# A change to a kernel

A Trainium2 kernel in Tile. Each change is traced through the code before it is run; then its result is given, and at the end why.

## The inputs

From the reference program:

~~~python
D_MODEL = 1024
BATCH = 1
SEQ = 512
DEPTH = 1
CTX_LEN = 256
GRID_W = 64
GLA_HEADS = 4
GLA_DK = 128
GLA_DV = 256
GLA_RANK = 16
GLA_TAU = 16.0
GLA_CHUNK = 64
GLA_QK = GLA_HEADS * GLA_DK
GLA_V = GLA_HEADS * GLA_DV
RET_HEADS = 4
RET_DK = 128
RET_DV = 256
RET_CHUNK = 128
RET_QK = RET_HEADS * RET_DK
RET_V = RET_HEADS * RET_DV
ROPE_BASE = 10000.0
N_GROUPS = 4
EXPERTS_PER_GROUP = 8
N_EXPERTS = N_GROUPS * EXPERTS_PER_GROUP
TOP_K = 2
EXPERT_FF = 256
MOE_BLOCK = 128
NORM_EPS = 1e-6
IN_SPLITS = (GLA_QK, GLA_QK, GLA_V, GLA_V, GLA_RANK, GLA_RANK,
             RET_QK, RET_QK, RET_V, RET_V, D_MODEL, D_MODEL)
IN_WIDTH = sum(IN_SPLITS)
kernel_name = 'hybrid_gla_retention_hmoe_dit_block'
_drawn_inputs = setup_inputs
def setup_inputs(seed: int = 0) -> dict:
    key = jax.random.key(seed)
    ks = jax.random.split(key, 24)
    def nrm(k, shape, scale):
        return jax.random.normal(k, shape, jnp.float32) * scale
    D = D_MODEL
    return {
        'x': nrm(ks[0], (BATCH, SEQ, D), 1.0),
        'c': nrm(ks[1], (BATCH, D), 1.0),
        'ctx': nrm(ks[2], (BATCH, CTX_LEN, D), 1.0),
        'c_ctx': nrm(ks[3], (D,), 1.0),
        'w_ada': nrm(ks[4], (DEPTH, D, 6 * D), D ** -0.5),
        'b_ada': nrm(ks[5], (DEPTH, 6 * D), 0.02),
        'norm_mix': 1.0 + nrm(ks[6], (DEPTH, D), 0.05),
        'norm_ffn': 1.0 + nrm(ks[7], (DEPTH, D), 0.05),
        'w_in': nrm(ks[8], (DEPTH, D, IN_WIDTH), D ** -0.5),
        'gla_lr_w': nrm(ks[9], (DEPTH, 2, GLA_RANK, GLA_QK), GLA_RANK ** -0.5),
        'gla_lr_b': nrm(ks[10], (DEPTH, 2, GLA_QK), 0.1),
        'gla_norm': 1.0 + nrm(ks[11], (DEPTH, GLA_DV), 0.05),
        'w_branch_gla': nrm(ks[12], (DEPTH, GLA_V, D), GLA_V ** -0.5),
        'w_branch_ret': nrm(ks[13], (DEPTH, RET_V, D), RET_V ** -0.5),
        'w_out': nrm(ks[14], (DEPTH, D, D), D ** -0.5),
        'w_router_group': nrm(ks[15], (DEPTH, D, N_GROUPS), D ** -0.5),
        'b_router_group': nrm(ks[16], (DEPTH, N_GROUPS), 0.01),
        'w_router_expert': nrm(ks[17], (DEPTH, D, N_EXPERTS), D ** -0.5),
        'b_router_expert': nrm(ks[18], (DEPTH, N_EXPERTS), 0.01),
        'w_expert_gate': nrm(ks[19], (DEPTH, N_EXPERTS, D, EXPERT_FF), D ** -0.5),
        'w_expert_up': nrm(ks[20], (DEPTH, N_EXPERTS, D, EXPERT_FF), D ** -0.5),
        'w_expert_down': nrm(ks[21], (DEPTH, N_EXPERTS, EXPERT_FF, D), EXPERT_FF ** -0.5),
        'norm_final': 1.0 + nrm(ks[22], (D,), 0.05),
    }
def setup_inputs(seed=0):
    import zlib
    import numpy as np
    out = dict(_drawn_inputs(seed))
    spreads = {}
    factors = {'b_router_group': 5.789, 'b_router_expert': 2.854, 'gla_lr_b': 2.741}
    for name, (base, spread) in spreads.items():
        noise = np.random.default_rng([zlib.crc32(name.encode()), seed]).standard_normal(out[name].shape)
        drawn = base * np.exp(spread * noise) if base else spread * noise
        out[name] = __import__('jax').numpy.asarray(drawn.astype(out[name].dtype))
    for name, factor in factors.items():
        out[name] = (out[name] * factor).astype(out[name].dtype)
    return out
~~~

## The kernel

This version passes the check below. Parts that the changes do not touch are left out, as marked.

~~~python
import math
from contextlib import ExitStack, nullcontext
from functools import partial
import numpy as np
import concourse.bass as bass
import concourse.tile as tile
from concourse import mybir
from concourse._compat import with_exitstack
F32 = mybir.dt.float32
F32R = mybir.dt.float32r
I32 = mybir.dt.int32
U8 = mybir.dt.uint8
U32 = mybir.dt.uint32
AF = mybir.ActivationFunctionType
OP = mybir.AluOpType
PSUM = bass.MemoryType.PSUM
D = 1024
T = 512
TC = 256
NK = 8
H = 4
DK = 128
DV = 256
EPS = 1e-6
TAU = 16.0
RSQ = DK ** -0.5
LEVELS = (64, 32, 16, 8, 4, 2, 1)
C_GQ, C_GK, C_GV, C_GG = 0, 512, 1024, 2048
C_LR, C_RQ, C_RK, C_RV, C_RG, C_MG, C_MR = 3072, 3104, 3616, 4128, 5152, 6176, 7200
V_C, V_CC, V_NM, V_NF, V_BA, V_GN, V_LB, V_N = 0, 8, 16, 24, 32, 80, 82, 90
K_ID, K_DM, K_QF, K_QB, K_KD, K_CO, K_SI, K_TR, K_N = 0, 128, 640, 1152, 1664, 1688, 2200, 2712, 2840
N4 = 24
N2 = 24
N1 = 9
NR = 9
NY = 4
NS = 3
NE = 9
NR = 5
SM = 4
SB = 3
def constants():
    k = np.zeros((128, K_N), np.float32)
    p = np.arange(128)
    k[:, K_ID:K_ID + 128] = np.eye(128)
    hh = np.arange(H, dtype=np.float64)
    lf, lb = np.log1p(-2.0 ** (-5.0 - hh)), np.log1p(-2.0 ** (-5.5 - hh))
    s, t = p[:, None].astype(np.float64), p[None, :].astype(np.float64)
    for h in range(H):
        k[:, K_DM + 128 * h:K_DM + 128 * (h + 1)] = RSQ * np.where(
            s <= t, np.exp(np.minimum((t - s) * lf[h], 0)), np.exp(np.minimum((s - t) * lb[h], 0)))
        k[:, K_QF + 128 * h:K_QF + 128 * (h + 1)] = np.exp((t + 1) * lf[h])
        k[:, K_QB + 128 * h:K_QB + 128 * (h + 1)] = np.exp((128 - t) * lb[h])
        k[:, K_KD + h] = RSQ * np.exp((127 - p) * lf[h])
        k[:, K_KD + 4 + h] = RSQ * np.exp(p * lb[h])
        k[:, K_KD + 8 + h] = RSQ * np.exp((255 - p) * lf[h])
        k[:, K_KD + 12 + h] = RSQ * np.exp((128 + p) * lb[h])
    inv = (np.float32(10000.0) ** (-np.arange(32, dtype=np.float32) / np.float32(32))).astype(np.float32)
    tt = np.arange(T)
    for i, pos in enumerate((tt // 64, tt % 64)):
        ang = pos.astype(np.float32)[:, None] * inv[None, :]
        co, si = np.cos(ang), np.sin(ang)
        for c in range(4):
            r = slice(128 * c, 128 * (c + 1))
            b = 128 * c + 64 * i
            k[:, K_CO + b:K_CO + b + 64] = np.concatenate([co[r], co[r]], 1)
            k[:, K_SI + b:K_SI + b + 64] = np.concatenate([-si[r], si[r]], 1)
    k[:, K_TR:K_TR + 128] = (p[:, None] < p[None, :])
    m = np.zeros((128, len(LEVELS), 128), np.float32)
    for i, L in enumerate(LEVELS):
        m[:, i] = (p[:, None] // (2 * L) == p[None, :] // (2 * L)) & (p[:, None] // L != p[None, :] // L)
    sm = np.ones((128, T), np.float32)
    sm[:, ::128] = 0
    return k, m.reshape(128, -1), sm
LGF = [float(math.exp(128 * math.log1p(-2.0 ** (-5.0 - h)))) for h in range(H)]
LGB = [float(math.exp(128 * math.log1p(-2.0 ** (-5.5 - h)))) for h in range(H)]
@with_exitstack
def kernel_body(ctx: ExitStack, tc: tile.TileContext, io, dbg=None):
    nc = tc.nc
    dbg = dbg or {}
    sb = ctx.enter_context(tc.tile_pool(name="sb", bufs=1))
    ps = ctx.enter_context(tc.tile_pool(name="ps", bufs=1, space=PSUM))
    dram = ctx.enter_context(tc.tile_pool(name="dram", bufs=1, space=bass.MemoryType.DRAM))
    st_x, st_w = ExitStack(), ExitStack()
    px = st_x.enter_context(tc.tile_pool(name="px", bufs=1, side="right", reuse_waits="tile"))
    pw = st_w.enter_context(tc.tile_pool(name="pw", bufs=1, reuse_waits="tile"))
    def t4(shape, name, dt=F32):
        return sb.tile(shape, dt, name=name, tag="s4", bufs=N4)
    def t2(shape, name, dt=F32):
        return pw.tile(shape, dt, name=name, tag="s2", bufs=N2)
    def t1(shape, name, dt=F32):
        return pw.tile(shape, dt, name=name, tag="s1", bufs=N1)
    def small(n, name, bufs=4):
        return sb.tile([128, n], F32, name=name, bufs=bufs)
    def pj(shape=(128, 512)):
        return ps.tile(list(shape), F32, name="pj", bufs=4)
    def sc(shape=(128, 512)):
        return ps.tile(list(shape), F32, name="sc", bufs=4)
    def rsqrt(var, n, name, eng, half=False, plus=None):
        v, y, a = small(n, name + "v"), small(n, name + "y"), small(n, name + "a")
        if plus is None:
            nc.vector.tensor_scalar(v, var, EPS, None, op0=OP.add)
        else:
            nc.vector.scalar_tensor_tensor(v, var, EPS, plus, op0=OP.add, op1=OP.add)
        nc.vector.tensor_scalar(y.bitcast(I32), v.bitcast(I32), -0.5, float(0x5f3759df), op0=OP.mult, op1=OP.add)
        eng.tensor_scalar(v, v, -0.5, None, op0=OP.mult)
        for _ in range(3):
            if n == 1 and eng is nc.vector:
                eng.scalar_tensor_tensor(a, y, y, v, op0=OP.mult, op1=OP.mult)
            else:
                eng.tensor_mul(a, y, y)
                eng.tensor_mul(a, a, v)
            if eng is nc.vector:
                eng.scalar_tensor_tensor(y, a, 1.5, y, op0=OP.add, op1=OP.mult)
            else:
                eng.tensor_scalar(a, a, 1.5, None, op0=OP.add)
                eng.tensor_mul(y, y, a)
        if half:
            eng.tensor_scalar(y, y, 0.5, None, op0=OP.mult)
        return y
    vecs = t1([V_N, 128], "vecs")
    for name, at, n in (("c", V_C, 8), ("c_ctx", V_CC, 8), ("norm_mix", V_NM, 8), ("norm_ffn", V_NF, 8),
                        ("b_ada", V_BA, 48), ("gla_norm", V_GN, 2), ("gla_lr_b", V_LB, 8)):
        src = io[name]
        nc.sync.dma_start(vecs[at:at + n], bass.AP(tensor=src.tensor, offset=src.offset, ap=[[128, n], [1, 128]]))
    idt = sb.tile([128, 128], F32, name="idt")
# ... lines 127 to 132 left out
    def load_ada(col):
        t = t4([128, NK, 128], "wada")
        nc.sync.dma_start(t, io["w_ada"][0].rearrange("(k p) c -> p k c", p=128)[:, :, col:col + 128])
        return t
# ... lines 137 to 139 left out
    def const(a, n, name, f):
        t = f([128, n], name)
        nc.scalar.dma_start(t, io["k_consts"][:, a:a + n])
        return t
    kd = sb.tile([128, 24], F32, name="kd")
    nc.scalar.dma_start(kd, io["k_consts"][:, K_KD:K_KD + 24])
    tri = sb.tile([128, 128], F32, name="tri")
    nc.scalar.dma_start(tri, io["k_consts"][:, K_TR:K_TR + 128])
    ones = sb.tile([128, 128], F32, name="ones")
# ... lines 149 to 160 left out
    dmat = const(K_DM, 512, "dmat", lambda sh, n: px.tile(sh, F32, name=n))
# ... lines 162 to 165 left out
    vT = sb.tile([128, V_N], F32, name="vT")
    nc.vector.tensor_copy(vT, vp[:, :V_N])
    scT = sb.tile([128, 2, 8], F32, name="scT")
    nc.scalar.activation(scT.rearrange("p a k -> p (a k)"), vT[:, V_C:V_C + 16], AF.Silu)
    bsc = sb.tile([128, 8], F32, name="bsc")
    nc.vector.tensor_scalar(bsc, vT[:, V_BA + 8:V_BA + 16], 1.0, None, op0=OP.add)
    ss = sb.tile([128, 6], F32, name="ss")
# ... lines 173 to 183 left out
    for j in range(NK):
# ... lines 185 to 191 left out
        row = sb.tile([2, 2, 128], F32, name="adarow", bufs=2)
# ... lines 193 to 200 left out
        for b, n, dh, dl in ((0, 4, xh, xl), (1, 2, ch, cl)):
            per = 8 // n
            if j % per == 0:
                if b:
                    xt[b] = t4([128, per, n * 128], "xh1", F32R), t4([128, per, n * 128], "xl1", F32R)
                else:
                    xt[b] = tuple(px.tile([128, per, n * 128], F32R, name=f"x{a}0_{j}") for a in "hl")
# ... lines 208 to 217 left out
    items = []
    def wsrc(src, r0, r1, c0, c1):
        return src[r0:r1, c0:c1].rearrange("(k p) c -> p k c", p=128)
    P3 = ((0, 0), (1, 0), (0, 1))
    def mm_tok(accs, w, a, first):
        wh, wl = w
        for out, (th, tl), sl, start in accs:
            for k in range(4):
                kk = 4 * a + k
                for n, (xi, wi) in enumerate(P3):
                    x = (th, tl)[xi][kk][:, sl]
                    nc.tensor.matmul(out, x, (wh, wl)[wi][:, k], start=(start and first and k == 0 and n == 0),
                                     stop=(a == 1 and k == 3 and n == 2), skip_group_check=True)
    def mm_feat(accs, w, a, first):
        wh, wl = w
        for out, (th, tl), f, start in accs:
            for k in range(4):
                kk = 4 * a + k
                for n, (xi, wi) in enumerate(P3):
                    nc.tensor.matmul(out, (wh, wl)[wi][:, k, 128 * f:128 * (f + 1)], (th, tl)[xi][kk],
                                     start=(start and first and k == 0 and n == 0),
                                     stop=(a == 1 and k == 3 and n == 2), skip_group_check=True)
    XL, XC = (xh, xl), (ch, cl)
    w_in = io["w_in"][0]
    def tok_block(src, col, X, with_ctx, done):
        st = {}
        def run(a, w):
            if a == 0:
                st["b"] = [pj((128, 2, 256)) for _ in range(3 if with_ctx else 2)]
            b = st["b"]
            accs = [(b[i // 2][:, i % 2], X, slice(128 * i, 128 * (i + 1)), i % 2 == 0) for i in range(4)]
            if with_ctx:
                accs += [(b[2][:, i], XC, slice(128 * i, 128 * (i + 1)), i == 0) for i in range(2)]
            mm_tok(accs, w, a, a == 0)
            if a == 1:
                done(*b)
        for a in range(2):
            items.append((wsrc(src, 512 * a, 512 * a + 512, col, col + 256), partial(run, a)))
    def feat_block(src, col, X, with_ctx, done):
        st = {}
        def run(a, w):
            if a == 0:
                st["b"] = [pj() for _ in range(3 if with_ctx else 2)]
            b = st["b"]
            accs = [(b[f], X, f, True) for f in range(2)]
            if with_ctx:
                accs += [(b[2][:, 256 * f:256 * (f + 1)], XC, f, f == 0) for f in range(2)]
            mm_feat(accs, w, a, a == 0)
            if a == 1:
                done(*b)
        for a in range(2):
            items.append((wsrc(src, 512 * a, 512 * a + 512, col, col + 256), partial(run, a)))
# ... lines 270 to 274 left out
    lrT = px.tile([64, T + TC], F32, name="lrT")
    for X, at, n in ((XL, 0, T), (XC, T, TC)):
# ... lines 277 to 282 left out
    Q, KK, KC, V, VC, G = {}, {}, {}, {}, {}, {}
    OG = {}
    gens = []
    B = {}
    def gates(pr):
        held, last = [], None
# ... lines 289 to 313 left out
    def gate_out(h):
        for b in range(2):
            th = t2([128, 2, 256], "th")
            g = G[h][:, 2 * b:2 * b + 2]
            nc.scalar.activation(th, g, AF.Tanh, scale=0.5)
            nc.gpsimd.tensor_mul(th, th, g)
            nc.gpsimd.tensor_add(g, g, th)
    def gla_head(h):
# ... lines 322 to 342 left out
        S = [t2([128, 2, 256], "S")]
# ... lines 344 to 383 left out
        A = t2([128, 4, 128], "A")
# ... lines 385 to 436 left out
    def ret_head(h):
# ... lines 438 to 445 left out
        S = [t2([128, 2, 256], "S")]
# ... lines 447 to 478 left out
        A = t2([128, 4, 128], "A")
# ... lines 480 to 488 left out
        mv = sb.tile([128, 4, 2], F32, name="mv", bufs=2)
        for c in range(4):
# ... lines 491 to 494 left out
            bn = sb.tile([128, 6], F32, name="bn", bufs=2)
# ... lines 496 to 508 left out
    def keep_v(h):
        def done(p0, p1, p2):
            V[h] = t4([128, 4, 256], "v")
            nc.scalar.copy(V[h][:, 0:2], p0)
            nc.scalar.copy(V[h][:, 2:4], p1)
            VC[h] = t2([128, 2, 256], "vc")
            nc.scalar.copy(VC[h], p2)
        return done
    def keep_g(h, gen):
        def done(p0, p1):
            G[h] = t4([128, 4, 256], "g")
            nc.scalar.copy(G[h][:, 0:2], p0)
            nc.scalar.copy(G[h][:, 2:4], p1)
            gens.append(gen(h % 4))
            if h == 1:
                gens.append(gates(1))
        return done
    def keep_gk(h):
        def done(p0, p1, p2):
            for i, p in enumerate((p0, p1)):
                KK[h + i] = t2([128, T], "k")
                nc.scalar.copy(KK[h + i], p)
                KC[h + i] = t1([128, TC], "kc")
                nc.scalar.copy(KC[h + i], p2[:, 256 * i:256 * (i + 1)])
        return done
    def keep_gq(h):
        def done(p0, p1):
            for i, p in enumerate((p0, p1)):
                Q[h + i] = t2([128, T], "q")
                nc.scalar.activation(Q[h + i], p, AF.Copy, scale=RSQ)
        return done
# ... lines 540 to 571 left out
    ada_b = [t4([128, D], f"adab{g}") for g in range(4)]
    def late_ada():
# ... lines 574 to 595 left out
        nc.sync.dma_start(nfb, bass.AP(tensor=io["norm_ffn"].tensor, offset=io["norm_ffn"].offset, ap=[[0, 128], [1, D]]))
        nc.vector.scalar_tensor_tensor(ada_b[2], ada_b[2], 1.0, nfb, op0=OP.add, op1=OP.mult)
# ... lines 598 to 603 left out
        col = sb.tile([128, 2, 8], F32, name="col")
# ... lines 605 to 616 left out
    hres = [None] * 4
    def transpose_out(h):
        for f in range(2):
# ... lines 620 to 624 left out
            if h < 4:
                gn = vT[:, V_GN + f:V_GN + f + 1]
                nc.scalar.activation(o[:, 0], p, AF.Copy, scale=gn)
                nc.vector.scalar_tensor_tensor(o[:, 1], p, gn, o[:, 0], op0=OP.mult, op1=OP.subtract)
            else:
                nc.scalar.copy(o[:, 0], p)
                nc.vector.tensor_sub(o[:, 1], p, o[:, 0])
            oT[2 * h + f] = o
        OG.pop(h)
    def keep_m(j):
        def done(p0, p1):
            for f, p in enumerate((p0, p1)):
                SG[2 * j + f] = t2([128, T], "sg")
                nc.scalar.activation(SG[2 * j + f], p, AF.Tanh, scale=0.5)
        return done
    def merge(br, j):
        def done(p0, p1):
            for f, p in enumerate((p0, p1)):
                i = 2 * j + f
                g = SG.pop(i)
                nc.vector.scalar_tensor_tensor(g, g, 1.0, p, op0=OP.add, op1=OP.mult)
                if br == 0:
                    Y1[i] = g
                else:
                    nc.gpsimd.tensor_add(g, g, Y1.pop(i))
                    yh[i], yl[i] = t2([128, T], "yh", F32R), t2([128, T], "yl", F32R)
                    nc.scalar.copy(yh[i], g)
                    nc.vector.tensor_sub(yl[i], g, yh[i])
        return done
    class Branch:
        def __init__(self, br, part):
            self.br, self.part = br, part
        def __getitem__(self, k):
            h = 4 * self.br + k // 2
            if 2 * h not in oT:
                transpose_out(h)
            return oT[8 * self.br + k][:, self.part]
    for br, (cm, wb) in enumerate(((C_MG, "w_branch_gla"), (C_MR, "w_branch_ret"))):
        for j in range(4):
            feat_block(w_in, cm + 256 * j, XL, False, keep_m(j))
        for j in range(4):
            feat_block(io[wb][0], 256 * j, (Branch(br, 0), Branch(br, 1)), False, merge(br, j))
    xf_d = dram.tile([T, D], F32, name="xf_d")
    ys_d = dram.tile([2 * T + 128, D], F32, name="ys_d")
    wr = sb.tile([128, NK, 40], F32, name="wr")
    rb = sb.tile([128, 40], F32, name="rb")
    nc.gpsimd.memset(wr[:, :, 4:8], 0.0)
    nc.gpsimd.memset(rb[:, 4:8], -3.0e38)
    nc.scalar.dma_start(wr[:, :, 0:4], io["w_router_group"][0].rearrange("(k p) c -> p k c", p=128))
    nc.scalar.dma_start(wr[:, :, 8:], io["w_router_expert"][0].rearrange("(k p) c -> p k c", p=128))
    for name, c0, c1 in (("b_router_group", 0, 4), ("b_router_expert", 8, 40)):
        nc.scalar.dma_start(rb[:, c0:c1], bass.AP(tensor=io[name].tensor, offset=io[name].offset,
                                                  ap=[[0, 128], [1, c1 - c0]]))
    def iota(shape, name, pattern, base=0, mult=0):
        t = sb.tile(shape, F32, name=name)
        nc.gpsimd.iota(t, pattern=pattern, base=base, channel_multiplier=mult, allow_small_or_imprecise_dtypes=True)
        return t
    iot = iota([128, 128], "iot", [[1, 128]])
    tok1 = iota([128, 4, 1], "tok1", [[128, 4], [0, 1]], mult=1)
    blk = iota([128, 9], "blk", [[128, 9]])
    oh = sb.tile([128, 4, 2, 32], F32, name="oh")
    wk = sb.tile([128, 4, 2], F32, name="wk")
    pre = sb.tile([128, 4, 32], F32, name="pre")
    tot = sb.tile([128, 32], F32, name="tot")
    cpos = sb.tile([128, 4, 2], F32, name="cpos")
    lg = sb.tile([128, 4, 40], F32, name="lg")
    mg = sb.tile([128, 4, 8], F32, name="mg")
    me = sb.tile([128, 4, 8], F32, name="me")
    os_ = sb.tile([128, 4, 32], F32, name="os")
    X = mybir.AxisListType.X
    starts = sb.tile([128, 33], F32, name="starts")
    nc.gpsimd.memset(starts[:, 0:1], 0.0)
    SS, CN, last = {}, [], {}
    def add_rows(i, cs, p, w):
        r = hres[i]
        nc.vector.tensor_mul(w, p, ada_b[0][:, cs])
        nc.vector.tensor_add(r[:, cs], r[:, cs], w)
    def squares(i, n, w):
        if n == 0:
            SS[i] = small(2, "hss", 4)
        nc.scalar.activation(w, hres[i][:, 512 * n:512 * (n + 1)], AF.Square, scale=1.0 / 32.0,
                             accum_out=SS[i][:, n:n + 1])
    def route_rows(i):
        r, ss, xf = hres[i], SS.pop(i), t4([128, D], "xf")
        hT = t4([128, NK, 128], "hT")
        pl = sc((128, 40))
# ... lines 711 to 729 left out
        gi, ei = (sb.tile([128, 8], U32, name=n, bufs=2) for n in ("gi", "ei"))
# ... lines 731 to 747 left out
    def gate_weights():
        ge, gw, e2, z = (sb.tile([128, 4] + sh, F32, name=n) for n, sh in (("ge", [4]), ("gw", []), ("e2", []), ("z", [])))
        nc.vector.tensor_sub(ge, lg[:, :, 0:4], mg[:, :, 0:1].to_broadcast([128, 4, 4]))
        nc.scalar.activation(ge, ge, AF.Exp)
        nc.vector.tensor_sub(e2, me[:, :, 1], me[:, :, 0])
        nc.scalar.activation(e2, e2, AF.Exp)
        nc.vector.tensor_reduce(gw, ge, axis=X, op=OP.add)
        nc.vector.scalar_tensor_tensor(z, e2, 1.0, gw, op0=OP.add, op1=OP.mult)
        nc.vector.reciprocal(wk[:, :, 0], z)
        nc.vector.tensor_mul(wk[:, :, 1], wk[:, :, 0], e2)
    wo = {}
    def out_stream(j):
        def done(p0, p1):
            w = t4([128, 4, 256], "rsd")
            for i in range(4):
                add_rows(i, slice(256 * j, 256 * (j + 1)), (p0, p1)[i // 2][:, i % 2], w[:, i])
            if j == 1:
                for b in range(2):
                    w = t4([128, 2, 512], "sqj")
                    for i in (2 * b, 2 * b + 1):
                        squares(i, 0, w[:, i % 2])
        tok_block(io["w_out"][0], 256 * j, (yh, yl), False, done)
    def out_tiles(j, a, w):
        wo[j, a] = w
        if (j, a) != (3, 1):
            return
        for i in range(4):
            p = pj()
            for c in range(2):
                for b in range(2):
                    mm_tok([(p[:, 256 * c:256 * (c + 1)], (yh, yl), slice(128 * i, 128 * (i + 1)), c == 0)],
                           wo[2 + c, b], b, b == 0)
                if c == 0 and i:
                    route_rows(i - 1)
            w = t4([128, 2, 512], "rsd")
            add_rows(i, slice(512, 1024), p, w[:, 0])
            squares(i, 1, w[:, 1])
        route_rows(3)
        wo.clear()
    n_wo = len(items)
    for j in range(2):
        out_stream(j)
    for j in range(2, 4):
        for a in range(2):
            items.append((wsrc(io["w_out"][0], 512 * a, 512 * a + 512, 256 * j, 256 * j + 256), partial(out_tiles, j, a)))
    n_pre = len(items)
    XS = []
    tokI = sb.tile([128, 8], I32, name="tokI")
    ctl = sb.tile([1, 64], I32, name="ctl")
    def sort_tokens():
        cn = CN[0]
        nc.vector.tensor_tensor_scan(starts[:, 1:], ones[:, :32], cn[:, 4], 0.0, OP.mult, OP.add)
        a, b = t4([128, 4, 32], "sta"), t4([128, 4, 2, 32], "stb")
        nc.vector.tensor_add(a, cn[:, 0:4], starts[:, None, 0:32].to_broadcast([128, 4, 32]))
        nc.vector.tensor_mul(b, a[:, :, None, :].to_broadcast([128, 4, 2, 32]), oh)
        nc.vector.tensor_reduce(cpos, b, axis=X, op=OP.add)
        cp = cpos.rearrange("p i k -> p (i k)")
        ge = sb.tile([128, 8, 9], F32, name="cge")
        nc.vector.tensor_tensor(ge, cp[:, :, None].to_broadcast([128, 8, 9]), blk[:, None, :].to_broadcast([128, 8, 9]),
                                OP.is_ge)
        oj = sb.tile([128, 8, 8], F32R, name="oj")
        sm = sb.tile([128, 8], F32, name="sm")
        nc.vector.tensor_reduce(sm, ge[:, :, 1:9], axis=X, op=OP.add)
        nc.gpsimd.tensor_sub(oj, ge[:, :, 0:8], ge[:, :, 1:9])
        nc.vector.scalar_tensor_tensor(sm, sm, -128.0, cp, op0=OP.mult, op1=OP.add)
        nc.gpsimd.tensor_mul(oj.rearrange("p (i k) j -> p i k j", k=2), oj.rearrange("p (i k) j -> p i k j", k=2),
                             tok1[:, :, :, None].to_broadcast([128, 4, 2, 8]))
        tab = sc((128, 8))
        P = t4([128, 8, 128], "P", F32R)
        for m in range(8):
            nc.vector.tensor_scalar(P[:, m], iot, sm[:, m:m + 1], None, op0=OP.is_equal)
            nc.tensor.matmul(tab, P[:, m], oj[:, m], start=(m == 0), stop=(m == 7))
        last["tok"] = nc.vector.tensor_copy(tokI, tab)
        nc.gpsimd.memset(XS[0][:, :, 1024:], 0.0)
        for j in range(4):
            fetch(j)
        nc.scalar.copy(ctl[:, 0:32], starts[0:1, 0:32])
        nc.scalar.copy(ctl[:, 32:64], cn[0:1, 4])
        nc.scalar.copy(pre, cn[:, 0:4])
        nc.scalar.copy(tot, cn[:, 4])
    XG = []
    def fetch(j):
        XG.append(y4(j))
        gather(XG[j], tokI[:, j:j + 1], T)
    fl = sb.tile([128, 3, 32], F32, name="fl")
    cum = sb.tile([128, 96], F32, name="cum")
    bno = sb.tile([128, 1], F32, name="bno")
    nc.gpsimd.memset(bno, 0.0)
    pcol = iota([128, 1], "pcol", [[0, 1]], mult=1)
    rowI = sb.tile([128, 8], I32, name="rowI")
    def overflow():
        nc.vector.tensor_tensor(fl, tot[:, None, :].to_broadcast([128, 3, 32]), blk[:, 1:4, None].to_broadcast([128, 3, 32]),
                                OP.is_gt)
        nc.vector.tensor_tensor_scan(cum, ones[:, :96], fl.rearrange("p l e -> p (l e)"), 0.0, OP.mult, OP.add)
        n = sb.tile([1, 1], I32, name="extra")
        nc.vector.tensor_copy(n, cum[0:1, 95:96])
        return nc.values_load(n, min_val=0, max_val=7)
    EX = {}
    def sorted_block(j):
        if j == 0:
            EX[0] = {"x": xe(0)}
        for b in range(2):
            p = sc((128, 4, 128))
            for k in range(4):
                kk = 4 * b + k
                nc.tensor.transpose(p[:, k], XG[j][:, 128 * kk:128 * (kk + 1)], ident)
            o = XS[0][:, 4 * b:4 * b + 4, 128 * j:128 * (j + 1)]
            if j == 0:
                h, l = EX[0]["x"]
                bs = slice(4 * b, 4 * b + 4)
                nc.scalar.copy(h[:, bs], p)
                nc.vector.tensor_sub(l[:, bs], p, h[:, bs])
            if b:
                nc.vector.tensor_copy(o, p)
            else:
                nc.scalar.copy(o, p)
        if j < 4:
            fetch(j + 4)
    IOff = bass.IndirectOffsetOnAxis
    def gather(buf, idx, rows, src=None):
        return nc.gpsimd.indirect_dma_start(out=buf, out_offset=None, in_=xf_d if src is None else src,
                                            in_offset=IOff(ap=idx, axis=0), bounds_check=rows - 1, oob_is_err=False)
    ACT, DVE, STE = mybir.EngineType.Activation, mybir.EngineType.DVE, mybir.EngineType.Pool
    STQ = nc.gpsimd
    PM = []
    def after(eng):
        return tc.issue_after(last[eng].ins) if eng in last else nullcontext()
    RING = {}
    def ring(kind, n, size, make):
        r = RING.setdefault(kind, [])
        if n < size:
            r.append(make())
        return r[n % size]
    def m1k(name, n, dt=F32):
        return ring(name, n, 2, lambda: PM[0].tile([128, 256], dt, name=name, tag="m1", bufs=6))
    def pm4(name, dt=F32):
        return PM[0].tile([128, D], dt, name=name, tag="m4", bufs=NR + 8)
    def y4(n):
        return ring("y", n, 4, lambda: pm4("y"))
    def xe(e):
        return tuple(ring(n, e, 2, lambda: pm4(n, F32R)).rearrange("p (k t) -> p k t", t=128) for n in ("xeh", "xel"))
    def take(e):
        with after(ACT), after(DVE):
            s = nc.values_load(ctl[0:1, e:e + 1], engines=[ACT, DVE], min_val=0, max_val=1024)
        x = XS[0][:, :, bass.ds(s, 128)]
        h, l = xe(e)
        last[ACT] = nc.scalar.copy(h, x)
        last[DVE] = nc.vector.tensor_sub(l, x, h)
        EX[e] = {"x": (h, l)}
    def gate_up(e, a, u, w):
        st = EX[e]
        if a == 0 and u == 0:
            st["gu"] = pj((128, 2, 256))
        for k in range(4):
            kk = 4 * a + k
            for n, (xi, wi) in enumerate(P3):
                nc.tensor.matmul(st["gu"][:, u], st["x"][xi][:, kk], w[wi][:, k],
                                 start=(a == 0 and u == 0 and k == 0 and n == 0), stop=(a == 1 and k == 3 and n == 2),
                                 skip_group_check=True)
        if a == 1 and u == 0 and e + 1 < 32:
            take(e + 1)
        if a == 1 and u == 1:
            hid = m1k("hid", e)
            nc.scalar.activation(hid, st["gu"][:, 0], AF.Silu)
            nc.vector.tensor_mul(hid, hid, st["gu"][:, 1])
            st["hid"] = hid
            if e == 0:
                hidden(0)
    def hidden(e):
        st = EX[e]
        p = sc((128, 2, 128))
        for k in range(2):
            nc.tensor.transpose(p[:, k], st["hid"][:, 128 * k:128 * (k + 1)], ident)
        hh, hl = (m1k(n, e, F32R).rearrange("p (k t) -> p k t", t=128) for n in ("hh", "hl"))
        nc.scalar.copy(hh, p)
        nc.vector.tensor_sub(hl, p, hh)
        st["h"] = hh, hl
    def down_proj(e, n2, w):
        st = EX[e]
        if n2 == 0:
            st["y"] = y4(8 + e)
        p = pj()
        for k in range(2):
            for n, (xi, wi) in enumerate(P3):
                nc.tensor.matmul(p, st["h"][xi][:, k], w[wi][:, k], start=(k == 0 and n == 0),
                                 stop=(k == 1 and n == 2))
        if n2 == 0 and e + 1 < 32:
            hidden(e + 1)
        if n2 == 0:
            nc.scalar.copy(st["y"][:, 0:512], p)
        else:
            nc.vector.tensor_copy(st["y"][:, 512:], p)
        if n2 == 1:
            if e:
                store(e - 1)
            if e == 31:
                store(e)
    def store(e):
        with after(STE):
            s = nc.values_load(ctl[0:1, e:e + 1], engines=[STE], min_val=0, max_val=1024)
            c = nc.values_load(ctl[0:1, 32 + e:33 + e], engines=[STE], min_val=0, max_val=512)
        sts = []
        for q in range(4):
            d = STQ.dma_start(ys_d[bass.ds(s + 32 * q, 32)], EX[e]["y"][32 * q:32 * q + 32], cond=c > 32 * q)
            for o in sts:
                tc.declare_no_dep(d.ins, o.ins, reason="rows of other slots")
            sts.append(d)
        last[STE] = sts[-1]
        del EX[e]
    for e in range(33):
        if e < 32:
            for a in range(2):
                for u, name in enumerate(("w_expert_gate", "w_expert_up")):
                    items.append((wsrc(io[name][0, e], 512 * a, 512 * a + 512, 0, 256), partial(gate_up, e, a, u)))
        if e:
            for n2 in range(2):
                items.append((wsrc(io["w_expert_down"][0, e - 1], 0, 256, 512 * n2, 512 * n2 + 512),
                              partial(down_proj, e - 1, n2)))
    raws, staged = {}, {}
    state = {"loaded": 0, "split": 0}
    ada = late_ada()
    gens.append(gates(0))
    def load(n):
        src = items[n][0]
        if n < n_pre:
            raw = t4([128, src.shape[1], src.shape[2]], "raw")
        else:
            m = n - n_pre
            raw = ring("raw", m, NE + NR, lambda: t4([128, D], "raw") if m < NE else pm4("raw"))
            raw = raw.rearrange("p (k c) -> p k c", k=src.shape[1])
        nc.sync.dma_start(raw, src)
        raws[n] = raw
    def split_h(n):
        raw = raws[n]
        parts = []
        for a in range(2):
            if n_wo + 4 <= n < n_pre:
                t = pwo[0].tile(list(raw.shape), F32R, name=f"wo{n - n_wo}{a}")
            elif n < n_pre:
                t = t4(list(raw.shape), "wh" if a == 0 else "wl", F32R)
            else:
                t = ring("wh" if a == 0 else "wl", n - n_pre, SM + 1, lambda: t4([128, D], "wh" if a == 0 else "wl", F32R))
                t = t.rearrange("p (k c) -> p k c", k=raw.shape[1])
            parts.append(t)
        nc.scalar.copy(parts[0], raw)
        staged[n] = tuple(parts)
    def split_l(n):
        h, l = staged[n]
        eng = nc.gpsimd if n > n_pre + SB and (n - n_pre) % 6 == 2 else nc.vector
        return eng.tensor_sub(l, raws.pop(n), h)
    def split(n):
        split_h(n)
        split_l(n)
    pwo, st_o = [], ExitStack()
    def upto(key, n, f):
        while state[key] <= min(n, len(items) - 1):
            f(state[key])
            state[key] += 1
    def pump(steps):
        while steps and gens:
            try:
                next(gens[0])
                steps -= 1
            except StopIteration:
                gens.pop(0)
    n_mr = n_wo - 8
    for i in range(-2, len(items)):
        if i == len(items) - 60:
            nc.vector.tensor_copy(rowI, cpos.rearrange("p i k -> p (i k)"))
        if i == len(items) - 8:
            extra = overflow()
        if i == len(items) - 60:
            nfin = t4([128, D], "nfin")
            nc.scalar.dma_start(nfin, bass.AP(tensor=io["norm_final"].tensor, offset=io["norm_final"].offset,
                                              ap=[[0, 128], [1, D]]))
        if i == n_mr:
            st_x.close()
            pwo.append(st_o.enter_context(tc.tile_pool(name="pwo", bufs=1, side="right", reuse_waits="tile")))
        if i == n_wo - 4:
            for j in range(4):
                hres[j] = t4([128, D], "hres")
                nc.scalar.dma_start(hres[j], io["x"][0, 128 * j:128 * (j + 1)])
        if i < n_pre:
            upto("loaded", min(i + 4 if i < n_wo else i + 5, n_pre - 1), load)
            upto("split", min(i + 2 if i < n_wo else i + 3, n_pre - 1), split)
            if i >= n_wo:
                upto("loaded", n_pre + NE - 1, load)
        if i == n_pre:
            st_o.close()
            XS.append(ctx.enter_context(tc.tile_pool(name="pxs", bufs=1, side="right", reuse_waits="tile")).tile(
                [128, NK, 1152], F32, name="XS"))
            st_w.close()
            PM.append(ctx.enter_context(tc.tile_pool(name="pm", bufs=1, reuse_waits="tile")))
            upto("loaded", i + NE + NR - 1, load)
            with tc.issue_after(last["route"].ins):
                for n in range(i, i + SB):
                    split_h(n)
            sort_tokens()
            with tc.issue_after(last["tok"].ins):
                for n in range(i, i + SB):
                    first = split_l(n)
                gate_weights()
            state["split"] = i + SB
            with tc.issue_after(first.ins):
                sorted_block(0)
        if i >= n_pre:
            upto("split", i + SM, split)
            upto("loaded", i + NE + NR + SM, load)
        if i >= 0:
            items[i][1](staged.pop(i))
            if i == n_pre:
                for j in range(1, 4):
                    sorted_block(j)
            elif i == n_pre + 1:
                for j in range(4, 8):
                    sorted_block(j)
            if i < n_pre:
                pump(3)
                if i >= 12:
                    next(ada, None)
    with tc.For_i(0, extra, 1) as b:
        nc.vector.tensor_scalar(bno, bno, 1.0, None, op0=OP.add)
        big, v = (t4([128, 3, 32], n) for n in ("big", "bigv"))
        nc.vector.scalar_tensor_tensor(big, cum.rearrange("p (l e) -> p l e", l=3), bno, fl, op0=OP.is_equal, op1=OP.mult)
        oe, ol = sb.tile([128, 1], F32, name="oe"), sb.tile([128, 1], F32, name="ol")
        nc.vector.tensor_mul(v, big, iot[:, None, 0:32].to_broadcast([128, 3, 32]))
        nc.vector.tensor_reduce(oe, v.rearrange("p l e -> p (l e)"), axis=X, op=OP.add)
        nc.vector.tensor_mul(v, big, blk[:, 1:4, None].to_broadcast([128, 3, 32]))
        nc.vector.tensor_reduce(ol, v.rearrange("p l e -> p (l e)"), axis=X, op=OP.add)
        orw = sb.tile([128, 1], F32, name="orw")
        nc.vector.tensor_mul(v, big, starts[:, None, 0:32].to_broadcast([128, 3, 32]))
        nc.vector.tensor_reduce(orw, v.rearrange("p l e -> p (l e)"), axis=X, op=OP.add)
        nc.vector.scalar_tensor_tensor(orw, ol, pcol, orw, op0=OP.add, op1=OP.add)
        octl = sb.tile([1, 1], I32, name="octl")
        nc.vector.tensor_copy(octl, oe[0:1])
        e = nc.values_load(octl, min_val=0, max_val=31)
        lp, mk = (sb.tile([128, 8], F32, name=n) for n in ("olp", "omk"))
        ohe = t4([128, 4, 2, 32], "ohe")
        nc.vector.tensor_mul(ohe, oh, pre[:, :, None, :].to_broadcast([128, 4, 2, 32]))
        nc.vector.tensor_reduce(lp, ohe.rearrange("p i k e -> p (i k) e"), axis=X, op=OP.add)
        nc.vector.tensor_scalar(lp, lp, ol, None, op0=OP.subtract)
        me1 = t4([128, 32], "me1")
        nc.vector.tensor_scalar(me1, iot[:, 0:32], oe, None, op0=OP.is_equal)
        nc.vector.tensor_mul(ohe, oh, me1[:, None, None, :].to_broadcast([128, 4, 2, 32]))
        nc.vector.tensor_reduce(mk, ohe.rearrange("p i k e -> p (i k) e"), axis=X, op=OP.add)
        nc.vector.scalar_tensor_tensor(mk, lp, 0.0, mk, op0=OP.is_ge, op1=OP.mult)
        nc.vector.scalar_tensor_tensor(mk, lp, 128.0, mk, op0=OP.is_lt, op1=OP.mult)
        ot1 = sb.tile([128, 4, 2], F32, name="ot1")
        nc.vector.scalar_tensor_tensor(ot1, mk.rearrange("p (i k) -> p i k", k=2), 1.0,
                                       tok1.to_broadcast([128, 4, 2]), op0=OP.mult, op1=OP.mult)
        nc.vector.tensor_add(ot1, ot1, mk.rearrange("p (i k) -> p i k", k=2))
        tb = sc((128, 1))
        P = t4([128, 8, 128], "P")
# ... lines 1101 to 1103 left out
        off, ov = sb.tile([128, 1], F32, name="off"), sb.tile([128, 1], F32, name="ov")
        oi, orow = sb.tile([128, 1], I32, name="oi"), sb.tile([128, 1], I32, name="orow")
# ... lines 1106 to 1110 left out
        nc.gpsimd.memset(xg, 0.0)
        gather(xg, oi, T)
        xt3 = t4([128, NK, 128], "xo")
        for b2 in range(2):
# ... lines 1115 to 1120 left out
        for u, name in enumerate(("w_expert_gate", "w_expert_up")):
            for a in range(2):
                w = t4([128, 4, 256], "raw")
                nc.sync.dma_start(w, io[name][0, bass.ds(e, 1)].rearrange("o (a k p) c -> a p (o k) c", a=2, p=128)[a])
                for k in range(4):
                    nc.tensor.matmul(pg[:, u], xt3[:, 4 * a + k], w[:, k], start=(a == 0 and k == 0),
                                     stop=(a == 1 and k == 3))
        hid = t4([128, 256], "hid")
        nc.scalar.activation(hid, pg[:, 0], AF.Silu)
# ... lines 1130 to 1136 left out
        for n2 in range(2):
            w = t4([128, 2, 512], "raw")
            nc.sync.dma_start(w, io["w_expert_down"][0, bass.ds(e, 1), :, 512 * n2:512 * (n2 + 1)].rearrange(
                "o (k p) c -> p (o k) c", p=128))
            p = pj()
            for k in range(2):
                nc.tensor.matmul(p, hT[:, k], w[:, k], start=(k == 0), stop=(k == 1))
            nc.scalar.copy(y[:, 512 * n2:512 * (n2 + 1)], p)
        nc.gpsimd.indirect_dma_start(out=ys_d, out_offset=IOff(ap=orow, axis=0), in_=y, in_offset=None,
                                     bounds_check=2 * T - 1, oob_is_err=False)
    nfin = t4([128, D], "nfin")
    nc.scalar.dma_start(nfin, bass.AP(tensor=io["norm_final"].tensor, offset=io["norm_final"].offset,
                                      ap=[[0, 128], [1, D]]))
    Y = []
    for i in range(4):
        Y.append((t4([128, D], "ya"), t4([128, D], "yb")))
        for k in range(2):
            gather(Y[i][k], rowI[:, 2 * i + k:2 * i + k + 1], 2 * T, ys_d[0:2 * T])
    for i, (ya, yb) in enumerate(Y):
        s1 = small(1, "fs")
        nc.scalar.activation(ya, ya, AF.Copy, scale=wk[:, i, 0:1])
        nc.vector.scalar_tensor_tensor(ya, yb, wk[:, i, 1:2], ya, op0=OP.mult, op1=OP.add)
        nc.vector.tensor_mul(ya, ya, ada_b[3])
        (nc.vector if i == 3 else nc.gpsimd).tensor_add(ya, ya, hres[i])
        nc.scalar.activation(yb, ya, AF.Square, scale=1.0 / 32.0, accum_out=s1)
        rs = rsqrt(s1, 1, "fr", nc.vector)
        nc.vector.scalar_tensor_tensor(ya, ya, rs, nfin, op0=OP.mult, op1=OP.mult)
        nc.sync.dma_start(io["out"][0, 128 * i:128 * (i + 1)], ya)
_INS = ['x', 'c', 'ctx', 'c_ctx', 'w_ada', 'b_ada', 'norm_mix', 'norm_ffn', 'w_in', 'gla_lr_w', 'gla_lr_b',
        'gla_norm', 'w_branch_gla', 'w_branch_ret', 'w_out', 'w_router_group', 'b_router_group',
        'w_router_expert', 'b_router_expert', 'w_expert_gate', 'w_expert_up', 'w_expert_down', 'norm_final']
def kernel(**inputs):
    import concourse.bacc as bacc
    from concourse.bass_utils import run_bass_kernel_spmd
    nc = bacc.Bacc("TRN2", target_bir_lowering=False, num_devices=1)
    k, m, s = constants()
    given = {n: np.ascontiguousarray(inputs[n]) for n in _INS}
    given.update(k_consts=k, k_masks=m, k_smask=s)
    arrays, io = {}, {}
    for n, a in given.items():
        arrays[f"in_{n}"] = a
        io[n] = nc.dram_tensor(f"in_{n}", a.shape, mybir.dt.from_np(a.dtype), kind="ExternalInput").ap()
    io["out"] = nc.dram_tensor("out_0", (1, T, D), F32, kind="ExternalOutput").ap()
    with tile.TileContext(nc) as tc:
        kernel_body(tc, io)
    r = run_bass_kernel_spmd(nc, [arrays], core_ids=[0])
    return r.results[0]["out_0"]
~~~

## The check

Each version is built for the chip and then run in the instruction-level simulator with its race detector on. The run must end, and the outputs must be finite and agree with the reference within bounds. A version can fail by a data race, a semaphore race, a deadlock, NaN or inf, wrong values, a read of memory that it has not written, or a refusal by the build. The simulator fills memory that was never written with NaN and refuses most reads of bytes that still belong to an earlier tile. Tile gives a tile its slot at its first write; tiles of one tag take their slots in the order in which the code first writes them, while other ready work may be reordered; a deadlock over slots is found when the kernel is built.

## Change 1, to the kernel above

~~~diff
--- before.py
+++ after.py
@@ -24,6 +24,7 @@
 EPS = 1e-6
 TAU = 16.0
 RSQ = DK ** -0.5
+NYS = 2 * T + 96
 LEVELS = (64, 32, 16, 8, 4, 2, 1)
 C_GQ, C_GK, C_GV, C_GG = 0, 512, 1024, 2048
 C_LR, C_RQ, C_RK, C_RV, C_RG, C_MG, C_MR = 3072, 3104, 3616, 4128, 5152, 6176, 7200
@@ -39,6 +40,8 @@
 NR = 5
 SM = 4
 SB = 3
+CH = 32
+PL = (0, 3)
 def constants():
     k = np.zeros((128, K_N), np.float32)
     p = np.arange(128)
@@ -665,7 +668,7 @@
         for j in range(4):
             feat_block(io[wb][0], 256 * j, (Branch(br, 0), Branch(br, 1)), False, merge(br, j))
     xf_d = dram.tile([T, D], F32, name="xf_d")
-    ys_d = dram.tile([2 * T + 128, D], F32, name="ys_d")
+    ys_d = dram.tile([NYS + 128, D], F32, name="ys_d")
     wr = sb.tile([128, NK, 40], F32, name="wr")
     rb = sb.tile([128, 40], F32, name="rb")
     nc.gpsimd.memset(wr[:, :, 4:8], 0.0)
@@ -793,7 +796,9 @@
     n_pre = len(items)
     XS = []
     tokI = sb.tile([128, 8], I32, name="tokI")
-    ctl = sb.tile([1, 64], I32, name="ctl")
+    ctl = sb.tile([1, 100], I32, name="ctl")
+    yst = sb.tile([128, 32], F32, name="yst")
+    gap = iota([128, 4, 8], "gap", [[32, 4], [0, 8]])
     def sort_tokens():
         cn = CN[0]
         nc.vector.tensor_tensor_scan(starts[:, 1:], ones[:, :32], cn[:, 4], 0.0, OP.mult, OP.add)
@@ -819,7 +824,7 @@
             nc.tensor.matmul(tab, P[:, m], oj[:, m], start=(m == 0), stop=(m == 7))
         last["tok"] = nc.vector.tensor_copy(tokI, tab)
         nc.gpsimd.memset(XS[0][:, :, 1024:], 0.0)
-        for j in range(4):
+        for j in range(6):
             fetch(j)
         nc.scalar.copy(ctl[:, 0:32], starts[0:1, 0:32])
         nc.scalar.copy(ctl[:, 32:64], cn[0:1, 4])
@@ -827,7 +832,7 @@
         nc.scalar.copy(tot, cn[:, 4])
     XG = []
     def fetch(j):
-        XG.append(y4(j))
+        XG.append((y4(j % 6) if j % 6 < 4 else xe(1)[j % 6 - 4].rearrange("p k t -> p (k t)").bitcast(F32)))
         gather(XG[j], tokI[:, j:j + 1], T)
     fl = sb.tile([128, 3, 32], F32, name="fl")
     cum = sb.tile([128, 96], F32, name="cum")
@@ -835,6 +840,36 @@
     nc.gpsimd.memset(bno, 0.0)
     pcol = iota([128, 1], "pcol", [[0, 1]], mult=1)
     rowI = sb.tile([128, 8], I32, name="rowI")
+    def result_rows():
+        t = tot.rearrange("p (a g) -> p g a", g=4)
+        y = yst.rearrange("p (a g) -> p g a", g=4)
+        w = y4(4)
+        inc, tp = (w[:, a:a + 32].rearrange("p (g a) -> p g a", g=4) for a in (0, 32))
+        pos = w[:, 64:192].rearrange("p (i e) -> p i e", i=4)
+        row = w[:, 192:448].rearrange("p (i k e) -> p i k e", i=4, k=2)
+        nc.vector.tensor_copy(tp, t)
+        nc.vector.tensor_tensor_scan(inc.rearrange("p g a -> p (g a)"), ones[:, :32], tp.rearrange("p g a -> p (g a)"),
+                                     0.0, OP.mult, OP.add)
+        nc.vector.tensor_add(inc, inc, gap)
+        nc.vector.tensor_sub(y, inc, tp)
+        nc.vector.tensor_copy(ctl[:, 64:96], yst[0:1])
+        nc.vector.tensor_copy(ctl[:, 96:100], inc[0:1, :, 7])
+        nc.gpsimd.tensor_add(pos, pre, yst[:, None, :].to_broadcast([128, 4, 32]))
+        nc.gpsimd.tensor_mul(row, pos[:, :, None, :].to_broadcast([128, 4, 2, 32]), oh)
+        rf = w[:, 448:456]
+        nc.vector.tensor_reduce(rf, row.rearrange("p i k e -> p (i k) e"), axis=X, op=OP.add)
+        nc.vector.tensor_copy(rowI, rf)
+        z = y4(5)[0:32]
+        nc.gpsimd.memset(z, 0.0)
+        zs = []
+        for g in range(3):
+            with after(STE):
+                r = nc.values_load(ctl[0:1, 96 + g:97 + g], engines=[STE], min_val=0, max_val=2 * T + 64)
+            last[STE] = STQ.dma_start(ys_d[bass.ds(r, 32)], z)
+            for o in zs:
+                tc.declare_no_dep(last[STE].ins, o.ins, reason="rows of other groups")
+            zs.append(last[STE])
+    STS = []
     def overflow():
         nc.vector.tensor_tensor(fl, tot[:, None, :].to_broadcast([128, 3, 32]), blk[:, 1:4, None].to_broadcast([128, 3, 32]),
                                 OP.is_gt)
@@ -861,8 +896,8 @@
                 nc.vector.tensor_copy(o, p)
             else:
                 nc.scalar.copy(o, p)
-        if j < 4:
-            fetch(j + 4)
+        if j < 2:
+            fetch(j + 6)
     IOff = bass.IndirectOffsetOnAxis
     def gather(buf, idx, rows, src=None):
         return nc.gpsimd.indirect_dma_start(out=buf, out_offset=None, in_=xf_d if src is None else src,
@@ -874,9 +909,9 @@
         return tc.issue_after(last[eng].ins) if eng in last else nullcontext()
     RING = {}
     def ring(kind, n, size, make):
-        r = RING.setdefault(kind, [])
-        if n < size:
-            r.append(make())
+        r = RING.setdefault(kind, {})
+        if n % size not in r:
+            r[n % size] = make()
         return r[n % size]
     def m1k(name, n, dt=F32):
         return ring(name, n, 2, lambda: PM[0].tile([128, 256], dt, name=name, tag="m1", bufs=6))
@@ -933,10 +968,8 @@
                                  stop=(k == 1 and n == 2))
         if n2 == 0 and e + 1 < 32:
             hidden(e + 1)
-        if n2 == 0:
-            nc.scalar.copy(st["y"][:, 0:512], p)
-        else:
-            nc.vector.tensor_copy(st["y"][:, 512:], p)
+        cs = slice(512 * n2, 512 * (n2 + 1))
+        nc.vector.tensor_mul(st["y"][:, cs], p, ada_b[3][:, cs])
         if n2 == 1:
             if e:
                 store(e - 1)
@@ -944,15 +977,16 @@
                 store(e)
     def store(e):
         with after(STE):
-            s = nc.values_load(ctl[0:1, e:e + 1], engines=[STE], min_val=0, max_val=1024)
+            s = nc.values_load(ctl[0:1, 64 + e:65 + e], engines=[STE], min_val=0, max_val=NYS)
             c = nc.values_load(ctl[0:1, 32 + e:33 + e], engines=[STE], min_val=0, max_val=512)
         sts = []
-        for q in range(4):
-            d = STQ.dma_start(ys_d[bass.ds(s + 32 * q, 32)], EX[e]["y"][32 * q:32 * q + 32], cond=c > 32 * q)
-            for o in sts:
+        for q in range(0, 128, CH):
+            d = STQ.dma_start(ys_d[bass.ds(s + q, CH)], EX[e]["y"][q:q + CH], cond=c > q)
+            for o in sts + [o for l in STS[-3:] for o in l]:
                 tc.declare_no_dep(d.ins, o.ins, reason="rows of other slots")
             sts.append(d)
         last[STE] = sts[-1]
+        STS.append(sts)
         del EX[e]
     for e in range(33):
         if e < 32:
@@ -993,7 +1027,7 @@
         staged[n] = tuple(parts)
     def split_l(n):
         h, l = staged[n]
-        eng = nc.gpsimd if n > n_pre + SB and (n - n_pre) % 6 == 2 else nc.vector
+        eng = nc.gpsimd if n > n_pre + SB and (n - n_pre) % 6 in PL else nc.vector
         return eng.tensor_sub(l, raws.pop(n), h)
     def split(n):
         split_h(n)
@@ -1012,12 +1046,10 @@
                 gens.pop(0)
     n_mr = n_wo - 8
     for i in range(-2, len(items)):
-        if i == len(items) - 60:
-            nc.vector.tensor_copy(rowI, cpos.rearrange("p i k -> p (i k)"))
         if i == len(items) - 8:
-            extra = overflow()
-        if i == len(items) - 60:
-            nfin = t4([128, D], "nfin")
+            with tc.issue_after(last[DVE].ins):
+                extra = overflow()
+            nfin = ring("raw", len(items) - n_pre, NE + NR, None)
             nc.scalar.dma_start(nfin, bass.AP(tensor=io["norm_final"].tensor, offset=io["norm_final"].offset,
                                               ap=[[0, 128], [1, D]]))
         if i == n_mr:
@@ -1061,6 +1093,7 @@
             elif i == n_pre + 1:
                 for j in range(4, 8):
                     sorted_block(j)
+                result_rows()
             if i < n_pre:
                 pump(3)
                 if i >= 12:
@@ -1075,7 +1108,7 @@
         nc.vector.tensor_mul(v, big, blk[:, 1:4, None].to_broadcast([128, 3, 32]))
         nc.vector.tensor_reduce(ol, v.rearrange("p l e -> p (l e)"), axis=X, op=OP.add)
         orw = sb.tile([128, 1], F32, name="orw")
-        nc.vector.tensor_mul(v, big, starts[:, None, 0:32].to_broadcast([128, 3, 32]))
+        nc.vector.tensor_mul(v, big, yst[:, None, :].to_broadcast([128, 3, 32]))
         nc.vector.tensor_reduce(orw, v.rearrange("p l e -> p (l e)"), axis=X, op=OP.add)
         nc.vector.scalar_tensor_tensor(orw, ol, pcol, orw, op0=OP.add, op1=OP.add)
         octl = sb.tile([1, 1], I32, name="octl")
@@ -1141,23 +1174,19 @@
             p = pj()
             for k in range(2):
                 nc.tensor.matmul(p, hT[:, k], w[:, k], start=(k == 0), stop=(k == 1))
-            nc.scalar.copy(y[:, 512 * n2:512 * (n2 + 1)], p)
+            cs = slice(512 * n2, 512 * (n2 + 1))
+            nc.vector.tensor_mul(y[:, cs], p, ada_b[3][:, cs])
         nc.gpsimd.indirect_dma_start(out=ys_d, out_offset=IOff(ap=orow, axis=0), in_=y, in_offset=None,
-                                     bounds_check=2 * T - 1, oob_is_err=False)
-    nfin = t4([128, D], "nfin")
-    nc.scalar.dma_start(nfin, bass.AP(tensor=io["norm_final"].tensor, offset=io["norm_final"].offset,
-                                      ap=[[0, 128], [1, D]]))
+                                     bounds_check=NYS - 1, oob_is_err=False)
     Y = []
     for i in range(4):
         Y.append((t4([128, D], "ya"), t4([128, D], "yb")))
         for k in range(2):
-            gather(Y[i][k], rowI[:, 2 * i + k:2 * i + k + 1], 2 * T, ys_d[0:2 * T])
+            gather(Y[i][k], rowI[:, 2 * i + k:2 * i + k + 1], NYS, ys_d[0:NYS])
     for i, (ya, yb) in enumerate(Y):
         s1 = small(1, "fs")
-        nc.scalar.activation(ya, ya, AF.Copy, scale=wk[:, i, 0:1])
+        nc.vector.scalar_tensor_tensor(ya, ya, wk[:, i, 0:1], hres[i], op0=OP.mult, op1=OP.add)
         nc.vector.scalar_tensor_tensor(ya, yb, wk[:, i, 1:2], ya, op0=OP.mult, op1=OP.add)
-        nc.vector.tensor_mul(ya, ya, ada_b[3])
-        (nc.vector if i == 3 else nc.gpsimd).tensor_add(ya, ya, hres[i])
         nc.scalar.activation(yb, ya, AF.Square, scale=1.0 / 32.0, accum_out=s1)
         rs = rsqrt(s1, 1, "fr", nc.vector)
         nc.vector.scalar_tensor_tensor(ya, ya, rs, nfin, op0=OP.mult, op1=OP.mult)
~~~

### Trace

1. The diff in order.
- Constants: `NYS` = 1120, `CH` = 32, `PL` = (0, 3).
- `ys_d` grows to 1248 rows of DRAM.
- `ctl` goes from 64 to 100 columns; new `yst` [128,32] and `gap` [128,4,8] in `sb`.
- `sort_tokens` fetches six blocks; `fetch` uses four `y` tiles and the two `xe(1)` tiles, bitcast to F32.
- New `result_rows` writes `yst`, `ctl[64:100]`, `rowI` and zeroes three gaps of `ys_d`.
- `ring` becomes a dict keyed by `n % size`.
- `down_proj` multiplies by `ada_b[3]` on VectorE for both halves.
- `store` reads `ctl[64+e]` and drops dependencies on the previous three experts' stores.
- `split_l` on GpSimd for residues 0 and 3.
- `overflow` is issued after `last[DVE]`; `nfin` takes a `raw` ring tile; the old `rowI` copy goes.
- Loop and tail use `yst`, `NYS`, `ada_b[3]` and `hres` in new places.

2. Layout, run by hand. With `"p (a g) -> p g a", g=4`, expert e = 4a+g. The scan runs over (g, a), so `inc` holds inclusive sums with group 0 = experts 0,4,...,28. `gap` adds 0, 32, 64, 96. `y = inc - tp` gives start rows. If all counts are 32: group 0 starts at 0 and ends at 256; group 1 starts at 288; group 2 at 576; group 3 at 864 and ends at 1120. In general the last end is 1024+96 = 1120 = `NYS`. `max_val=NYS` holds for s, and s+128 ≤ 1248, the row count of `ys_d`. For the gap rows, `inc[0:1,:,7]` gives 256, 544, 832 here; at most 1024+64, which is `2*T + 64`. The indices agree.

3. Do overlapping stores remain ordered? Expert e writes chunks while `c > q`, hence at most c+31 rows. The excess lands in experts e+4, e+8, ... or behind the group: in the 32-row gap, or for the last group in the spare rows of `ys_d` from `NYS` on. `STS[-3:]` covers e-1, e-2, e-3, which are other groups, so their rows are disjoint at any counts. For e=4 the exempt experts are 1, 2, 3; expert 0's list is not exempt and the dependency stays. For e=31 it stays on 27, which waited on 23, and so down to 3. The garbage of expert 0 is therefore overwritten by expert 4 afterwards, never the reverse. A count above 128 writes 128 rows, all its own. The four chunks of one expert start 32 rows apart and are disjoint.

4. Do the zero fills collide with stores? They come from `result_rows`, before `store(0)` in `down_proj(1)`, and their handles are not put into `STS`, so no store is exempt from them. Among themselves they are 32 rows in different gaps. A later spill into a gap is ordered behind the zeros. The final gathers name `ys_d[0:NYS]`: 1024 token rows plus 3×32 gap rows make 1120, all written.

5. `rowI`: `pos = pre + yst`, masked by `oh`, summed over e. `pre` is a copy of `cn[:, 0:4]`, the same term that `a` added to `starts`; hence the new row is rank plus the new start. Columns in w: 0–31, 32–63, 64–191 (4×32), 192–447 (4×2×32), 448–455; no overlap within 1024. `pre` and `tot` are written in `sort_tokens`, before the call. The GpSimd operands are all SBUF, so its lack of PSUM access does not bite.

6. Ring and fetch. `fetch(0..3)` make y0–y3; `fetch(4)`, `fetch(5)` take `xe(1)[0]` and `xe(1)[1]`. The dict lets slot 1 exist before slot 0; `xe(0)` then makes slot 0 in `sorted_block(0)`. `fetch(6)` goes to y0 after block 0's transposes, `fetch(7)` to y1 after block 1's. Tag `m4` counts 5 raw + 4 y + 2 xeh + 2 xel = 13 = `NR + 8`. No slot is ever waited for, whatever the first-write order.
Is `xe(1)` overwritten early? `take(1)` is in item `n_pre+2`, while blocks 4 and 5 are traced after item `n_pre+1`. Tile orders the copy behind those reads, and `h`, `l` are rewritten in full before any matmul. The gather sees F32 on both sides because of the bitcast, so no cast occurs.

7. Scratch in `result_rows`: `w = y4(4)` is y0, last read by block 6; `z = y4(5)` is y1, last read by block 7. Both blocks are traced before `result_rows()`. Then `y4(8)` is y0 and `y4(9)` is y1; the multiply for expert 1 must wait for the zero DMAs' read of z, an ordinary tracked hazard. Every column of `y` is written before its store.

8. `down_proj`: `tensor_mul(st["y"][:, cs], p, ada_b[3][:, cs])` has one PSUM input and one SBUF input; the Trainium skill's PSUM page allows VectorE at most one PSUM tensor input. Is the gate valid per row? The old tail applied the same tile to all four token blocks, and a gate on columns commutes with the sum weighted by `wk`: wk0·(g·y0)+wk1·(g·y1)+hres equals the old formula. Late_ada's body is left out, but its generator is pulled in the items before `n_pre`. The overflow loop applies the gate as well, so no row misses it.

9. `nfin`: `len(items) - n_pre` = 32·6 = 192; 192 % 14 = 10, an existing key, so `make=None` is not called. The last raw in slot 10 is m=178. At `len(items) - 8`, m is 184, so item 178 was split and consumed; all loads up to 191 have been issued, none into slot 10 again. The second load after the loop is gone, but this one stays untouched until the tail.

10. `issue_after(last[DVE].ins)`: `take(31)` was traced in expert 30, before item m=184, so the edge points backwards. Split on GpSimd: n = `n_pre+6` is residue 0, `n_pre+9` residue 3; `n_pre+3` fails `n > n_pre + SB` and stays on VectorE. Both inputs and the F32R output are in SBUF. Each piece depends only on earlier traced work, so no cycle appears with the stores on the same queue.

11. More stores in flight on GpSimd's queue. The DMA page warns that two DMAs sharing one semaphore can satisfy each other's wait; Tile generates these semaphores, and the printed code has long kept 14 raw loads outstanding on the sync queue. No hand-written wait is involved.

12. Overflow loop: `v = big * yst` replaces the start correctly. How invalid rows get an out-of-range index lies in left-out lines; with `bounds_check=NYS - 1` a small offset would matter only if some expert exceeds 128 of 1024 assignments over 32 experts, against a mean of 32. No guess is made about that offset. The tail's first `scalar_tensor_tensor` line reads `hres`, resident since the output projection. SBUF growth is about 400 bytes per partition.

13. Nothing found fails. The riskiest access is a store of expert e beside those of e-1 to e-3 with the dependency removed; `nc.vector.tensor_add(inc, inc, gap)` closes it by leaving 32 rows between the groups against a spill of at most 31. Residual doubts are the F32 write into an F32R tile and the unseen overflow offset. The forecast is a pass.

Verdict before the run: it passes the check (chance of passing: 84 in 100).

### Result

The version passed the check.

## Why change 1 passed

A near version deadlocked:

~~~text
DeadlockException: Deadlock detected!
Tile tp_7866 (needed by I-7867, InstTensorCopy from kernel.py::846) is waiting for a slot of tag 's4' of pool 'sb' (bufs=24); all of that tag's slots are held by adab3_593, hres_6752, hres_6754, hres_6756, hres_6758, raw_6924, raw_6926, raw_6928, raw_6930, raw_6932, raw_6934, raw_6936, raw_6938, raw_6940, wh_7630, wh_7633, wh_7636, wh_7729, wh_7733, wl_7631, wl_7634, wl_7637, wl_7730, wl_7734.
Tile pj_8712 (needed by I-8713, InstMatmult from kernel.py::935) is waiting for a slot of tag 'pj' (without tag= or offset=, a tile's tag is its name) of pool 'ps' (bufs=4); all of that tag's slots are held by pj_8534, pj_8550, pj_8661, pj_8677.
[cut]
~~~

From that version to this one (the hunks that bear on the fault; 11 others are left out):

~~~diff
--- before.py
+++ after.py
@@ -842,6 +844,8 @@
         t = tot.rearrange("p (a g) -> p g a", g=4)
         y = yst.rearrange("p (a g) -> p g a", g=4)
-        inc, pos, row = t4([128, 4, 8], "inc"), t4([128, 4, 32], "pos"), t4([128, 4, 2, 32], "row")
-        tp = t4([128, 4, 8], "tp")
+        w = y4(4)
+        inc, tp = (w[:, a:a + 32].rearrange("p (g a) -> p g a", g=4) for a in (0, 32))
+        pos = w[:, 64:192].rearrange("p (i e) -> p i e", i=4)
+        row = w[:, 192:448].rearrange("p (i k e) -> p i k e", i=4, k=2)
         nc.vector.tensor_copy(tp, t)
         nc.vector.tensor_tensor_scan(inc.rearrange("p g a -> p (g a)"), ones[:, :32], tp.rearrange("p g a -> p (g a)"),
@@ -853,8 +857,8 @@
         nc.gpsimd.tensor_add(pos, pre, yst[:, None, :].to_broadcast([128, 4, 32]))
         nc.gpsimd.tensor_mul(row, pos[:, :, None, :].to_broadcast([128, 4, 2, 32]), oh)
-        rf = t4([128, 8], "rowF")
+        rf = w[:, 448:456]
         nc.vector.tensor_reduce(rf, row.rearrange("p i k e -> p (i k) e"), axis=X, op=OP.add)
         nc.vector.tensor_copy(rowI, rf)
-        z = t4([32, D], "zero")
+        z = y4(5)[0:32]
         nc.gpsimd.memset(z, 0.0)
         zs = []
~~~

The place that could break is the scratch of `result_rows`, traced after item `n_pre + 1`. By then pool `sb`'s tag `s4` is full, and the near version's message lists its 24 holders: `adab3`, four `hres`, nine `raw`, five `wh`, five `wl`. The last three groups are rings (`NE` = 9, `SM + 1` = 5) reused until almost the last expert item, so none frees early.

The near version took `inc`, `pos`, `row`, `tp`, `rowF` and `zero` from `t4`. Its first write, `nc.vector.tensor_copy(tp, t)`, is the waiting InstTensorCopy. `ctl[:, 64:96]` comes from `tp` through `inc` and `yst`, and `store` reads it. Likely, blocked stores keep the four `y` buffers, which blocks the evacuations that free `pj`; the message's second wait, an InstMatmult for `pj`, fits. The matmuls that would release the rings then never run.

This version writes the scratch into `w = y4(4)` and `z = y4(5)`. Those are the existing y0 and y1 of tag `m4`, whose last reads, by blocks 6 and 7, are traced earlier. No new slot is requested.

The deciding rule, a tile needing a free slot at its first write, comes from the message. The stores' removed dependencies hold by the 32-row `gap`.

On a chip. No chip run of this version is shown, and a pass in the simulator leaves that open.

The trace in hindsight. Step 7 decided it, with step 6's count of 13 `m4` tiles: y0 and y1 are reused after their last reads. The trace never counted `s4`, so it did not see why the scratch sits there; that is the partial miss. Steps 8 and 12 rest partly on left-out lines (`late_ada`, the index of invalid overflow rows). Step 11's "14 raw loads outstanding" is a guess about timing; the code gives only a ring of 14. The pass settles the F32 write into an F32R tile for the checker. Whether the overflow loop ran is not shown.

To carry over. When scratch is added in the middle of a loop whose ring tiles stay alive to the end, count the tag's slots at its first write. Reusing a ring tile whose last read is traced earlier needs no new slot.
